# A change to a kernel

A Trainium2 kernel in Tile. Each change is traced through the code before it is run; then its result is given, and at the end why.

## The inputs

From the reference program:

~~~python
D_MODEL = 2048
BATCH = 1
SEQ = 128
DEPTH = 2
DEC_BATCH = 1
DEC_SEQ = 256
PAST_LEN = 128
GRID_W = 64
D_ATT = 1024
D_HY = 1024
D_MIX = D_ATT + D_HY
HEAD_DIM = 128
N_HEADS = D_ATT // HEAD_DIM
N_KV_HEADS = 4
GROUP = N_HEADS // N_KV_HEADS
D_KV = N_KV_HEADS * HEAD_DIM
Q_BLOCK = 128
ROPE_THETA = 10000.0
ROPE_PAIRS_AXIS = HEAD_DIM // 4
SHORT_CONV = 3
POS_BANDS = 16
POS_EMB = 1 + 2 * POS_BANDS
FILT_HID = 64
DECAY_TARGET = 1e-2
FAST_DECAY_PCT = 0.3
SLOW_DECAY_PCT = 1.5
DECAY_SHIFT = 0.05
EPS = 1e-6
SPLIT_Q = D_ATT
SPLIT_K = SPLIT_Q + D_KV
SPLIT_V = SPLIT_K + D_KV
SPLIT_GA = SPLIT_V + D_ATT
SPLIT_HY = SPLIT_GA + 3 * D_HY
D_IN = SPLIT_HY + D_HY
kernel_name = "hymba_attn_hyena_prefix_dit_step"
_drawn_inputs = setup_inputs
def setup_inputs(seed: int = 0) -> dict:
    key = jax.random.key(seed)
    ks = jax.random.split(key, 26)
    def nrm(k, shape, s):
        return jax.random.normal(k, shape, jnp.float32) * s
    return {
        "x_prompt": nrm(ks[0], (BATCH, SEQ, D_MODEL), 1.0),
        "x_sample": nrm(ks[1], (DEC_BATCH, DEC_SEQ, D_MODEL), 1.0),
        "cache_k": nrm(ks[2], (DEC_BATCH, DEPTH, PAST_LEN, N_KV_HEADS, HEAD_DIM), 1.0),
        "cache_v": nrm(ks[3], (DEC_BATCH, DEPTH, PAST_LEN, N_KV_HEADS, HEAD_DIM), 1.0),
        "c": nrm(ks[4], (DEC_BATCH, D_MODEL), 1.0),
        "c_ctx": nrm(ks[5], (D_MODEL,), 1.0),
        "norm_g": 1.0 + nrm(ks[6], (DEPTH, D_MODEL), 0.1),
        "w_ada": nrm(ks[7], (DEPTH, D_MODEL, 3 * D_MODEL), 0.02),
        "b_ada": nrm(ks[8], (DEPTH, 3 * D_MODEL), 0.01),
        "w_in": nrm(ks[9], (DEPTH, D_MODEL, D_IN), D_MODEL ** -0.5),
        "q_norm_g": 1.0 + nrm(ks[10], (DEPTH, HEAD_DIM), 0.1),
        "k_norm_g": 1.0 + nrm(ks[11], (DEPTH, HEAD_DIM), 0.1),
        "conv_w": nrm(ks[12], (DEPTH, SHORT_CONV, 3 * D_HY), 0.5),
        "conv_b": nrm(ks[13], (DEPTH, 3 * D_HY), 0.02),
        "filt_w1": nrm(ks[14], (DEPTH, POS_EMB, FILT_HID), POS_EMB ** -0.5),
        "filt_b1": nrm(ks[15], (DEPTH, FILT_HID), 0.02),
        "filt_w2": nrm(ks[16], (DEPTH, FILT_HID, FILT_HID), FILT_HID ** -0.5),
        "filt_b2": nrm(ks[17], (DEPTH, FILT_HID), 0.02),
        "filt_w3": nrm(ks[18], (DEPTH, FILT_HID, 2 * D_HY), 0.02),
        "filt_freq": 1.0 + nrm(ks[19], (DEPTH, FILT_HID), 0.1),
        "hy_bias": nrm(ks[20], (DEPTH, D_HY), 0.1),
        "w_out": nrm(ks[21], (DEPTH, D_MIX, D_MODEL), D_MIX ** -0.5),
        "final_norm_g": 1.0 + nrm(ks[22], (D_MODEL,), 0.1),
    }
def setup_inputs(seed=0):
    import zlib
    import numpy as np
    out = dict(_drawn_inputs(seed))
    spreads = {}
    factors = {'cache_k': 3.094,
     'b_ada': 4.805,
     'q_norm_g': 8.0,
     'conv_b': 5.052,
     'filt_b1': 4.094,
     'filt_b2': 3.885}
    for name, (base, spread) in spreads.items():
        noise = np.random.default_rng([zlib.crc32(name.encode()), seed]).standard_normal(out[name].shape)
        drawn = base * np.exp(spread * noise) if base else spread * noise
        out[name] = __import__('jax').numpy.asarray(drawn.astype(out[name].dtype))
    for name, factor in factors.items():
        out[name] = (out[name] * factor).astype(out[name].dtype)
    return out
~~~

## The kernel

This version passes the check below. Parts that the changes do not touch are left out, as marked.

~~~python
import math
from contextlib import ExitStack
import numpy as np
import concourse.bass as bass
import concourse.tile as tile
from concourse import mybir
from concourse._compat import with_exitstack
F32 = mybir.dt.float32
F32R = mybir.dt.float32r
AF = mybir.ActivationFunctionType
ALU = mybir.AluOpType
AX = mybir.AxisListType
PSUM = bass.MemoryType.PSUM
DRAM = bass.MemoryType.DRAM
D = 2048
KT = 16
LAT = 256
CTX = 128
T = LAT + CTX
HD = 128
EPS = 1e-6
SCALE = 1.0 / math.sqrt(HD)
GRID_W = 64
NL = 2
RAWB = 8
PAB = 1
HOW = 'PMMMMMMMMMMMDDDD'
R_P = 4
BP = 15
R_PB = 0
R_PO = 0
OP = 1
SQ = 3
LB = 2
AH = 2
START = 'aaaaaaaaaaaaaaaaakaaaaqaaaakaaqaakaaqakq'
AB = 1
AB0 = 1
FIN = 0
MB = 0
EB = 0.8
W0, W1, W2, W3, W4 = 6, 8, 4, 24, 0
LP = 2
R_Q = [1, 1, 1, 3, 2, 2, 6, 6]
R_X0 = [4] * 8
R_X1 = [4] * 6 + [5] * 3 + [2, 0, 0, 0, 2, 4, 3]
R_G = [7, 5, 3, 3, 3, 4, 6, 6] + [7] * 7 + [0]
R_O = [5] + [6] * 14 + [0]
BUD = 2.0
V_C, V_BADA, V_NG, V_FG, V_CONV, V_QK, V_F = 0, 32, 128, 160, 176, 368, 624
V_W = 627
C_FL, C_IL, C_FC, C_IC, C_RC, C_RS, C_ID, C_TN = 0, 512, 768, 1024, 1280, 1408, 1664, 1792
C_W = 1795
INV2PI = 1.0 / (2.0 * math.pi)
MAGIC = 12582912.0
PI_A = 6.28125
PI_B = float(np.float32(2.0 * math.pi - 6.28125))
PI_B = float(np.frombuffer((np.frombuffer(np.float32(PI_B).tobytes(), np.uint32) & np.uint32(0xFFFFF000)).tobytes(), np.float32)[0])
PI_C = float(np.float32(2.0 * math.pi - 6.28125 - PI_B))
PI_CLAMP = 3.1415925
@with_exitstack
def step_kernel(ctx, tc, xT, vec, cst, delta, zfeat, fw, ada, wb, wc, wo, ck, cv, qk1, yT, nk, nv):
    nc = tc.nc
    pool = lambda name, bufs, **k: ctx.enter_context(tc.tile_pool(name=name, bufs=bufs, **k))
    one = pool("one", 1)
    rawp = pool("rawp", RAWB)
    hip = pool("hip", 3)
    lop = pool("lop", 3)
    tp = pool("tp", 3)
    xp = pool("xp", 3)
    sm = pool("sm", 4)
    accs_p = pool("accs_p", PAB)
    accp = pool("accp", 8, space=PSUM)
    adap = accp
    bgp = accp
    dram = pool("dram", 1, space=DRAM)
    XM = one.tile([128, KT, T], F32, name="XM")
    hh = one.tile([128, KT, T], F32R, name="hh")
    hl = one.tile([128, KT, T], F32R, name="hl")
    C = one.tile([128, C_W], F32, name="C")
    V = one.tile([128, V_W], F32, name="V")
    P1 = one.tile([128, 3072], F32, name="P1")
    P2 = one.tile([128, 4096], F32, name="P2")
    P3 = one.tile([128, 3072], F32, name="P3")
    P4 = one.tile([128, 2560], F32, name="P4")
    acc2 = one.tile([128, T], F32, name="acc2")
    rs = acc2
    scT = one.tile([128, KT, 32], F32, name="scT")
    ones = one.tile([128, 128], F32, name="ones")
    eps = one.tile([128, 1], F32, name="eps")
    mod = [one.tile([128, 48, 2], F32, name=f"mod{l}") for l in range(NL)]
    asc = [one.tile([128, KT, 2], F32, name=f"asc{l}") for l in range(NL)]
    Hd = [[dram.tile([128, 6, 512], F32, name=f"Hd{l}{h}") for h in range(2)] for l in range(NL)]
    x1d = dram.tile([KT, 128, T], F32, name="x1d")
    ident = C[:, C_ID:C_ID + 128]
    FL = C[:, C_FL:C_FL + 512].rearrange("p (s e f) -> p s e f", s=2, e=2)
    ILe = C[:, C_IL:C_IL + 256].rearrange("p (s t) -> p s t", s=2)
    FC = C[:, C_FC:C_FC + 256].rearrange("p (s f) -> p s f", s=2)
    IC = C[:, C_IC:C_IC + 256].rearrange("p (s t) -> p s t", s=2)
    ROPC = C[:, C_RC:C_RC + 128].rearrange("p (m i) -> p m i", m=2)
    ROPS = C[:, C_RS:C_RS + 256].rearrange("p (m d) -> p m d", m=2)
    BADA = V[:, V_BADA:V_BADA + 96].rearrange("p (l f) -> p l f", l=2)
    NG = V[:, V_NG:V_NG + 32].rearrange("p (l f) -> p l f", l=2)
    FG = V[:, V_FG:V_FG + 16]
    CONV = V[:, V_CONV:V_CONV + 192].rearrange("p (l f k) -> p l f k", l=2, k=4)
    QKG = V[:, V_QK:V_QK + 256].rearrange("p (s d) -> p s d", s=2)
    mm = nc.tensor.matmul
    SEG = ((0, LAT, 0), (LAT, T, 1))
    def bg_bank():
        return bgp.tile([128, 512], F32, name="bgb", tag="bk")
    def tt():
        return tp.tile([128, 512], F32, name="tt", tag="tt")
    units = []
    state = {"load": 0, "step": 0, "dq": 0}
    class Unit:
        def __init__(self, src, kind, **kw):
            self.src, self.kind, self.kw = src, kind, kw
            self.raw, self.nxt, self.dq = [None, None], None, 0
            self.pq, self.late, self.mid = 0, False, False
            self.hi, self.lo = [None, None], [None, None]
    def load_to(n):
        while state["load"] < min(n, 2 * len(units)):
            i, h = divmod(state["load"], 2)
            u = units[i]
            u.raw[h] = rawp.tile([128, 1024], F32, name="raw", tag="raw")
            nc.sync.dma_start(out=u.raw[h], in_=u.src[:, h * 1024:(h + 1) * 1024])
            if h == 1 and 4 <= i < 8:
                x_load(i - 4)
            state["load"] += 1
    def split(u, h):
        if u is None or u.kind == "ada" or u.hi[h] is not None:
            return
        hi = hip.tile([128, 1024], F32R, name="hi", tag="hi")
        lo = lop.tile([128, 1024], F32R, name="lo", tag="lo")
        src = u.raw[h]
        nc.scalar.copy(hi, src)
        nc.vector.tensor_tensor(lo, src, hi.bitcast(F32), ALU.subtract)
        u.hi[h], u.lo[h] = hi, lo
# ... lines 139 to 141 left out
    def add(fn, cost, after=0):
        bg.append((state["step"] + after, cost, fn))
    def run_urgent():
        now = [x for x in urgent if x[0] <= state["step"]]
        urgent[:] = [x for x in urgent if x[0] > state["step"]]
        for _, fn in now:
            fn()
    def run_fins():
        while fins and fins[0][0] <= state["step"]:
            fins.pop(0)[1]()
    def run_bg(budget):
        run_fins()
        run_urgent()
        run_hq()
        while bg and budget > 0 and bg[0][0] <= state["step"]:
            _, cost, fn = bg.pop(0)
            fn()
            budget -= cost
    def drain_bg():
        while fins:
            fins.pop(0)[1]()
        while urgent:
            urgent.sort(key=lambda x: x[0])
            urgent.pop(0)[1]()
        while bg:
            bg.pop(0)[2]()
    ada_bank = {}
    def ada_mm(u):
        l, ch, kc = u.kw["l"], u.kw["ch"], u.kw["kc"]
        if kc == 0:
            ada_bank[0] = adap.tile([128, 512], F32, name="adab", tag="bk")
        part = ada_bank[0]
        for t in range(4):
            mm(part[32 * t:32 * t + 32, :], scT[:, kc * 4 + t, :], u.raw[t // 2][:, (t % 2) * 512:(t % 2 + 1) * 512],
               start=(kc == 0), stop=(kc == 3))
        if kc == 3:
            sb = accs_p.tile([128, 512], F32, name="adsb", tag=f"pa{ch % 2}")
            nc.scalar.copy(sb, part)
            (fins if FIN else urgent).append((state["step"] + 1, lambda: ada_fin(l, ch, sb)))
    def ada_fin(l, ch, sb):
        if True:
            tb = bg_bank()
            for f in range(4):
                nc.tensor.transpose(tb[:, f * 128:(f + 1) * 128], sb[:, f * 128:(f + 1) * 128], ident)
            red = sm.tile([128, 4, 2], F32, name="red", tag="red")
            nc.vector.tensor_reduce(
                out=red, in_=tb.rearrange("p (f t w) -> p f w t", f=4, t=4)[:, :, 0:2, :], op=ALU.add, axis=AX.X)
            f0 = ch * 4
            nc.vector.tensor_tensor(mod[l][:, f0:f0 + 4, :], red,
                                    BADA[:, l, f0:f0 + 4].unsqueeze(2).to_broadcast([128, 4, 2]), ALU.add)
            if 4 <= ch < 8:
                scale_gain(l, f0)
            if l == 0 and ch < 8:
                ready(ch % 4)
    got, hq = [0] * 4, []
    def ready(j):
        got[j] += 1
        if got[j] == 3:
            for n, ks in enumerate(((0,), (1,), (2,), (3,)) if j < 3 else ((0, 1), (2, 3))):
                hq.append((state["step"] + n * (j < 3), j, [4 * j + k for k in ks]))
    def run_hq(j=-1):
        while hq and (hq[0][0] <= state["step"] or hq[0][1] <= j):
            make_h(0, hq.pop(0)[2])
    def have_rstd():
        rstd2()
        for j in range(4):
            ready(j)
    pacc = {}
    vq, pq = [], []
    def ada_acc(u):
        l, ch, kc, mix = u.kw["l"], u.kw["ch"], u.kw["kc"], u.kw["how"] == "M"
        if kc == 0:
            pacc[0] = {"left": 32}
        st = pacc[0]
        def done():
            st["left"] -= 1
            if st["left"] == 0:
                urgent.append((state["step"] + 1, lambda: ada_sum(l, ch, st)))
        def op(t, v):
            if v not in st:
                st[v] = accs_p.tile([128, 512], F32, name=f"pa{v}", tag=f"pa{v}")
            acc = st[v]
            w = u.raw[t // 2][:, (t % 2) * 512:(t % 2 + 1) * 512]
            k = kc * 4 + t
            sc = scT[:, k, v:v + 1]
            if v == 0 and mix:
                if k == 0:
                    nc.scalar.mul(acc, w, sc)
                else:
                    p = tt()
                    nc.scalar.mul(p, w, sc)
                    nc.gpsimd.tensor_tensor(acc, acc, p, ALU.add)
            elif k == 0:
                nc.vector.tensor_scalar(acc, w, sc, None, ALU.mult)
            else:
                nc.vector.scalar_tensor_tensor(out=acc, in0=w, scalar=sc, in1=acc, op0=ALU.mult, op1=ALU.add)
            done()
        for t in range(4):
            for v in range(2):
                (pq if v == 0 and mix else vq).append(lambda t=t, v=v: op(t, v))
    def run_q(q, n):
        for _ in range(n):
            q.pop(0)()
    def ada_sum(l, ch, acc):
        b = bg_bank()
        for v in range(2):
            for h in range(2):
                o = 64 * v + 32 * h
                mm(b[o:o + 32, 0:256], ones[:, 0:32], acc[v][:, h * 256:(h + 1) * 256], start=True, stop=True)
        sb = tt()
        nc.scalar.copy(sb[:, 0:256], b[:, 0:256])
        urgent.append((state["step"] + 1, lambda: ada_fin2(l, ch, sb)))
    def ada_fin2(l, ch, sb):
        tb = bg_bank()
        for f in range(2):
            nc.tensor.transpose(tb[:, f * 128:(f + 1) * 128], sb[:, f * 128:(f + 1) * 128], ident)
        f0 = ch * 4
        for v in range(2):
            nc.vector.tensor_tensor(
                mod[l][:, f0:f0 + 4, v].rearrange("p (h f) -> p h f", h=2),
                tb[:, 0:256].rearrange("p (f v h w) -> p v h f w", f=2, v=2, h=2)[:, v, :, :, 0],
                BADA[:, l, f0:f0 + 4].rearrange("p (h f) -> p h f", h=2), ALU.add)
        if 4 <= ch < 8:
            scale_gain(l, f0)
    def scale_gain(l, f0):
        k0 = f0 - 16
        nc.vector.scalar_tensor_tensor(
            out=asc[l][:, k0:k0 + 4, :], in0=mod[l][:, f0:f0 + 4, :], scalar=1.0,
            in1=NG[:, l, k0:k0 + 4].unsqueeze(2).to_broadcast([128, 4, 2]), op0=ALU.add, op1=ALU.mult)
    def sumsq(kt):
        sq = tt()
        nc.scalar.activation(sq[:, :T], XM[:, kt, :], AF.Square)
        if kt == 0:
            nc.vector.tensor_copy(acc2, sq[:, :T])
        elif kt < KT - 1:
            (nc.vector if kt > 13 or state["step"] < 30 else nc.gpsimd).tensor_tensor(acc2, acc2, sq[:, :T], ALU.add)
        else:
            rsb[1] = sq
    rsb = {}
    def rstd1():
        sq = rsb[1]
        b = bg_bank()
        for m in range(3):
            for n, a in enumerate((acc2, sq)):
                mm(b[:, m:m + 1], a[:, m * 128:(m + 1) * 128], ones[:, 0:1], start=(n == 0), stop=(n == 1))
        r = sm.tile([128, 3], F32, name="r", tag="r")
        nc.scalar.activation(r, b[:, 0:3], AF.Sqrt, bias=eps, scale=1.0 / D)
        nc.vector.reciprocal(r, r)
        dg = tt()
        nc.vector.tensor_tensor(dg[:, :T].rearrange("p (m t) -> p m t", m=3),
                                ident.unsqueeze(1).to_broadcast([128, 3, 128]),
                                r.unsqueeze(2).to_broadcast([128, 3, 128]), ALU.mult)
        rsb[1] = dg
    def rstd2():
        dg = rsb[1]
        b2 = bg_bank()
        mm(b2[:, :T], ones, dg[:, :T], start=True, stop=True)
        nc.scalar.copy(rs, b2[:, :T])
        rsb[0] = b2
    def make_h(l, kts):
        ts = []
        for kt in kts:
            t = tt()
            ts.append(t)
            r = rsb[0] if kt < 2 else rs
            for a, b, v in SEG:
                nc.vector.scalar_tensor_tensor(out=t[:, a:b], in0=XM[:, kt, a:b], scalar=asc[l][:, kt, v:v + 1],
                                               in1=r[:, a:b], op0=ALU.mult, op1=ALU.mult)
        for kt, t in zip(kts, ts):
            for a, b, v in SEG:
                nc.scalar.activation(hh[:, kt, a:b], t[:, a:b], AF.Identity, bias=mod[l][:, kt, v:v + 1])
        for kt, t in zip(kts, ts):
            for a, b, v in SEG:
                nc.vector.scalar_tensor_tensor(out=hl[:, kt, a:b], in0=t[:, a:b], scalar=mod[l][:, kt, v:v + 1],
                                               in1=hh[:, kt, a:b].bitcast(F32), op0=ALU.add, op1=ALU.subtract)
    def split_mix(kt):
        nc.scalar.copy(hh[:, kt, :], XM[:, kt, :])
        nc.vector.tensor_tensor(hl[:, kt, :], XM[:, kt, :], hh[:, kt, :].bitcast(F32), ALU.subtract)
    def sin_of(out, x):
        k = tt()
        nc.vector.tensor_scalar(k[:, :T], x, INV2PI, MAGIC, ALU.mult, ALU.add)
        nc.vector.tensor_scalar(k[:, :T], k[:, :T], MAGIC, None, ALU.subtract)
        for c in (PI_A, PI_B, PI_C):
            nc.vector.scalar_tensor_tensor(out=x, in0=k[:, :T], scalar=-c, in1=x, op0=ALU.mult, op1=ALU.add)
        nc.vector.tensor_scalar(x, x, PI_CLAMP, -PI_CLAMP, ALU.min, ALU.max)
        nc.scalar.activation(out, x, AF.Sin)
    w3 = [hip.tile([128, 1024], F32, name=f"w3{i}", tag="hi") for i in range(2)]
    fs = lop.tile([128, 640], F32, name="fs", tag="lo")
    fz, fw1, fw2 = fs[:33, 0:T], fs[:33, 384:512], fs[:, 512:640]
    hrow = [P1[0:1, 2048:2560], P1[0:1, 1024:1536]]
    hd1, hd2, fx = P1[:, 1024:1024 + T], P1[:, 1536:1536 + T], P1[:, 2048:2048 + T]
    dl = P1[:, 0:1024]
    win = P2[:, 0:3072].rearrange("p (t c) -> p t c", t=3)
    w3s, w3d = P3[:, 0:1024], P3[:, 1024:2048]
    def ffn(n):
        bias, fr = V[:, V_F + n:V_F + n + 1], V[:, V_F + 2:V_F + 3]
        lhsT, rhs, out = ((fw1, fz, hd1), (fw2, hd1, hd2))[n]
        b = bg_bank()
        mm(b[:, :T], lhsT, rhs, start=True, stop=True)
        nc.vector.tensor_scalar(fx, b[:, :T], bias, fr, ALU.add, ALU.mult)
        sin_of(out, fx)
    def warm(n):
        b = bg_bank()
        for _ in range(n):
            mm(b[:, 0:128], ones, ones, start=True, stop=True)
    def ffn_load():
        nc.vector.memset(fw2, 0.0)
        nc.sync.dma_start(out=fz, in_=zfeat)
        nc.sync.dma_start(out=fw1, in_=fw[0:33, 0:128])
        for l in range(NL):
            nc.sync.dma_start(out=fw2[64 * l:64 * l + 64, 64 * l:64 * l + 64],
                              in_=fw[33 + 64 * l:33 + 64 * l + 64, 0:64])
    def load_hrow(l, hf):
        nc.gpsimd.dma_start(out=hrow[hf], in_=fw[289:290, (2 * l + hf) * 512:(2 * l + hf + 1) * 512])
    def filt_prep():
        for hf in range(2):
            load_hrow(0, hf)
        for t in range(3):
            nc.scalar.activation(win[:, t, :], dl, AF.Exp, scale=C[:, C_TN + t:C_TN + t + 1])
        nc.vector.tensor_tensor(w3s, w3[0], w3[1], ALU.add)
        nc.vector.tensor_tensor(w3d, w3[0], w3[1], ALU.subtract)
        for t in range(3):
            nc.vector.tensor_scalar(win[:, t, :], win[:, t, :], 0.05, None, ALU.add)
# ... lines 365 to 367 left out
    def filt_h(l, hf, t, s):
        b = bg_bank()
        w = w3s if s == 0 else w3d
        pr = slice(64 * l, 64 * l + 64)
        mm(b, hd2[pr, t * 128:(t + 1) * 128], w[pr, hf * 512:(hf + 1) * 512], start=True, stop=True)
        dst = pieces[hf][t * 2 + s]
        nc.vector.tensor_tensor(dst, b, win[:, t, hf * 512:(hf + 1) * 512], ALU.mult)
        if s == 0 and t != 1:
            nc.vector.tensor_tensor(dst[0:1, :], dst[0:1, :], hrow[hf], ALU.add)
            if t == 2 and l == 0:
                load_hrow(1, hf)
        hsd[hf, t, s] = dst
    def filt_H(l, hf, s):
        bs = [bg_bank() for _ in range(2)]
# ... lines 382 to 391 left out
    def filt_Hc(l, hf, s):
        b = bg_bank()
        mm(b, FC[:, s, :], hsd[hf, 2, s], start=True, stop=True)
        nc.scalar.mul(hsd[hf, 2, s], b, 1.0 / CTX)
        if l == 0:
            spill(l, hf, s, (2,))
    def spill(l, hf, s, ts):
        for t in ts:
            (nc.gpsimd if l == 0 else nc.sync).dma_start(out=Hd[l][hf][:, 2 * t + s, :], in_=pieces[hf][t * 2 + s])
    qT = P1.rearrange("p (h t) -> p h t", h=8)
    kT = P2[:, 0:2048].rearrange("p (h t) -> p h t", h=4)
    VV = P2[:, 2048:4096].rearrange("p (t c) -> p t c", t=4)
    def tr4(src, dst):
        b = bg_bank()
        for h in range(4):
            nc.tensor.transpose(b[:, h * 128:(h + 1) * 128], src[:, h * 128:(h + 1) * 128], ident)
        nc.scalar.copy(dst, b.rearrange("p (h t) -> p h t", h=4))
    def qk_norm(l, g, m):
        isk = g == 2
        R = P4 if isk else P3
        r = R[:, m * 512:(m + 1) * 512]
        sq = tt()
        nc.scalar.activation(sq, r, AF.Square)
        ss = sm.tile([128, 4], F32, name="ss", tag="ss")
        nc.vector.tensor_reduce(out=ss, in_=sq.rearrange("p (h d) -> p h d", h=4), op=ALU.add, axis=AX.X)
        nc.vector.tensor_scalar(ss, ss, 1.0 / HD, EPS, ALU.mult, ALU.add)
        nc.scalar.activation(ss, ss, AF.Sqrt)
        nc.vector.reciprocal(ss, ss)
        r3 = r.rearrange("p (h d) -> p h d", h=4)
        for h in range(4):
            nc.vector.scalar_tensor_tensor(out=r3[:, h, :], in0=r3[:, h, :], scalar=ss[:, h:h + 1],
                                           in1=QKG[:, 1 if isk else 0, :], op0=ALU.mult, op1=ALU.mult)
        src = r
        if m < 2:
            o = R[:, 1536 + m * 512:1536 + (m + 1) * 512]
            sw = tt()
            o4 = o.rearrange("p (h i two) -> p h i two", h=4, two=2)
            c2 = ROPC[:, m, :].unsqueeze(1).unsqueeze(3).to_broadcast([128, 4, 64, 2])
            s2 = ROPS[:, m, :].rearrange("p (i two) -> p i two", two=2)
            r4 = r.rearrange("p (h i two) -> p h i two", h=4, two=2)
            nc.vector.tensor_tensor(o4, r4, c2, ALU.mult)
            w4 = sw.rearrange("p (h i two) -> p h i two", h=4, two=2)
            for e in range(2):
                nc.vector.tensor_tensor(w4[:, :, :, e], r4[:, :, :, 1 - e],
                                        s2[:, :, e].unsqueeze(1).to_broadcast([128, 4, 64]), ALU.mult)
            nc.vector.tensor_tensor(o, o, sw, ALU.add)
            src = o
# ... lines 439 to 446 left out
    def v_evac(l, m, bank):
        t = m if m < 2 else 3
        nc.scalar.copy(VV[:, t, :], bank)
        if m == 2:
            nc.gpsimd.dma_start(out=nv[l], in_=VV[:, 3, :])
    def load_cache(l):
        t = tt()
        nc.gpsimd.dma_start(out=t, in_=ck[l])
        nc.gpsimd.dma_start(out=VV[:, 2, :], in_=cv[l])
        return t
    turn = {"p": 0, "pt": 0}
    def prob():
        turn["p"] = (turn["p"] + 1) % 2
        return P4[:, turn["p"] * 384:(turn["p"] + 1) * 384]
    def probT():
        turn["pt"] = (turn["pt"] + 1) % 2
        return P4[:, 768 + turn["pt"] * 768:768 + (turn["pt"] + 1) * 768].rearrange("p (k t) -> p k t", k=3)
    def softmax(b, n, p):
        mx = sm.tile([128, 1], F32, name="mx", tag="mx")
        nc.vector.reduce_max(mx, b[:, :n], axis=AX.X)
        nc.vector.tensor_scalar(mx, mx, -SCALE, None, ALU.mult)
        z = sm.tile([128, 1], F32, name="z", tag="z")
        nc.scalar.activation(p, b[:, :n], AF.Exp, bias=mx, scale=SCALE, accum_out=z)
        nc.vector.reciprocal(z, z)
        nc.scalar.mul(p, p, z)
    def att_lat(h):
        kv = h // 2
        st = {}
        def s1():
            st["p"] = []
            for qb in range(2):
                b = bg_bank()
                mm(b[:, :384], qT[:, h, qb * 128:(qb + 1) * 128], kT[:, kv, 0:384], start=True, stop=True)
                p = prob()
                softmax(b, 384, p)
                st["p"].append(p)
        def s2():
            pt = probT()
            for qb in range(2):
                b = bg_bank()
                for k in range(3):
                    nc.tensor.transpose(b[:, k * 128:(k + 1) * 128], st["p"][qb][:, k * 128:(k + 1) * 128], ident)
                nc.scalar.copy(pt[:, :, qb * 128:(qb + 1) * 128], b[:, :384].rearrange("p (k t) -> p k t", k=3))
            st["pt"] = pt
        def s3():
            b = bg_bank()
            for k in range(3):
                mm(b[:, :256], VV[:, k, kv * 128:(kv + 1) * 128], st["pt"][:, k, :], start=(k == 0), stop=(k == 2))
            nc.scalar.copy(XM[:, h, :LAT], b[:, :256])
        return s1, s2, s3
    def att_ctx(kv):
        st = {}
        def s1():
            st["p"] = []
            for i in range(2):
                b = bg_bank()
                mm(b[:, :128], qT[:, 2 * kv + i, 256:384], kT[:, kv, 384:512], start=True, stop=True)
                p = prob()
                softmax(b, 128, p[:, :128])
                st["p"].append(p)
        def s2():
            pt = probT()
            b = bg_bank()
            for i in range(2):
                nc.tensor.transpose(b[:, i * 128:(i + 1) * 128], st["p"][i][:, :128], ident)
            nc.scalar.copy(pt[:, 0, :], b[:, :256])
            st["pt"] = pt
        def s3():
            b = bg_bank()
            mm(b[:, :256], VV[:, 3, kv * 128:(kv + 1) * 128], st["pt"][:, 0, :], start=True, stop=True)
            nc.scalar.copy(XM[:, 2 * kv:2 * kv + 2, LAT:T], b[:, :256].rearrange("p (h t) -> p h t", h=2))
        return s1, s2, s3
    def queue_attention():
        items = [att_lat(h) for h in range(8)] + [att_ctx(k) for k in range(4)]
        n = len(items)
        for j in range(n + 2):
            def go(j=j):
                if j >= 2:
                    items[j - 2][2]()
                if 1 <= j <= n:
                    items[j - 1][1]()
                if j < n:
                    items[j][0]()
            add(go, 3.2, j)
    zT = P3.rearrange("p (t c) -> p t c", t=3)
    Hh = P2[:, 0:3072].rearrange("p (j c) -> p j c", j=6)
    Y = P1.rearrange("p (j c) -> p j c", j=6)
    CS = [P4[:, 512 * i:512 * (i + 1)] for i in range(4)]
    def conv(l, f, bank, out):
        w = lambda k: CONV[:, l, f, k:k + 1]
        nc.scalar.activation(out, bank[:, :T], AF.Identity, bias=w(3), scale=w(1))
        for a, b, _ in SEG:
            for k, o, i in ((0, a + 1, a), (2, a, a + 1)):
                n = b - a - 1
                nc.vector.scalar_tensor_tensor(out=out[:, o:o + n], in0=bank[:, i:i + n], scalar=w(k),
                                               in1=out[:, o:o + n], op0=ALU.mult, op1=ALU.add)
    def z_transpose(i, z):
        b = bg_bank()
        for t in range(3):
            nc.tensor.transpose(b[:, t * 128:(t + 1) * 128], z[:, t * 128:(t + 1) * 128], ident)
        nc.scalar.copy(zT[:, :, i * 128:(i + 1) * 128], b[:, :384].rearrange("p (t c) -> p t c", t=3))
    def load_H(l, hf):
        nc.sync.dma_start(out=Hh, in_=Hd[l][hf])
    def cmul(yr, yi, c, s, re, g):
        t0, t1 = tt(), tt()
        nc.vector.tensor_tensor(yr, c, re, ALU.mult)
        nc.vector.tensor_tensor(t0, s, g, ALU.mult)
        nc.vector.tensor_tensor(yi, c, g, ALU.mult)
        nc.vector.tensor_tensor(t1, s, re, ALU.mult)
        nc.vector.tensor_tensor(yr, yr, t0, ALU.subtract)
        nc.vector.tensor_tensor(yi, yi, t1, ALU.add)
    def hy_fwd_ctx(hf):
        c = slice(hf * 512, (hf + 1) * 512)
        bs = [bg_bank() for _ in range(2)]
        for s in range(2):
            mm(bs[s], FC[:, s, :], zT[:, 2, c], start=True, stop=True)
        cmul(Y[:, 4, :], Y[:, 5, :], bs[0], bs[1], Hh[:, 4, :], Hh[:, 5, :])
    def hy_fwd_lat(hf):
        c = slice(hf * 512, (hf + 1) * 512)
        for s in range(2):
            bs = [bg_bank() for _ in range(2)]
            for e in range(2):
                mm(bs[e], FL[:, s, e, :], zT[:, e, c], start=True, stop=True)
            t = tt()
            nc.scalar.copy(t, bs[0])
            nc.vector.tensor_tensor(CS[2 * s], t, bs[1], ALU.add)
            if s == 0:
                nc.vector.tensor_tensor(CS[1], t, bs[1], ALU.subtract)
            else:
                nc.vector.scalar_tensor_tensor(out=CS[3], in0=t, scalar=-1.0, in1=bs[1], op0=ALU.mult, op1=ALU.add)
    def hy_mul(k):
        cmul(Y[:, 2 * k, :], Y[:, 2 * k + 1, :], CS[k], CS[2 + k], Hh[:, 2 * k, :], Hh[:, 2 * k + 1, :])
    def hy_fold():
        for r in range(2):
            nc.vector.tensor_tensor(CS[r], Y[:, r, :], Y[:, 2 + r, :], ALU.add)
            nc.vector.tensor_tensor(CS[2 + r], Y[:, r, :], Y[:, 2 + r, :], ALU.subtract)
    def hy_inv(hf, i):
        b = bg_bank()
        c = slice(i * 128, (i + 1) * 128)
        for e in range(2):
            o = b[:, e * 128:(e + 1) * 128]
            mm(o, CS[2 * e][:, c], FL[:, 0, 1, :] if e else ILe[:, 0, :], start=True, stop=False)
            mm(o, CS[3 - 2 * e][:, c], FL[:, 1, 1, :] if e else ILe[:, 1, :], start=False, stop=True)
        for s in range(2):
            mm(b[:, LAT:T], Y[:, 4 + s, c], IC[:, s, :], start=(s == 0), stop=(s == 1))
        f = 8 + hf * 4 + i
        xl = XM[:, f, :LAT].rearrange("p (i e) -> p i e", e=2)
        nc.vector.tensor_tensor(xl, xl, b[:, :LAT].rearrange("p (e i) -> p i e", e=2), ALU.mult)
        nc.vector.tensor_tensor(XM[:, f, LAT:], XM[:, f, LAT:], b[:, LAT:T], ALU.mult)
    accs = {}
    def b_mm(u):
        l, g, kc = u.kw["l"], u.kw["g"], u.kw["kc"]
        if kc == 0:
            accs[g] = [accp.tile([128, 512], F32, name="acc", tag="bk") for _ in range(3)]
# ... lines 601 to 614 left out
    def b_evac(u):
        l, g, kc = u.kw["l"], u.kw["g"], u.kw["kc"]
        if kc != 3:
            return
        for m in range(3):
            if g == 3:
                v_evac(l, m, accs[g][m])
            else:
                nc.scalar.copy((P4 if g == 2 else P3)[:, m * 512:(m + 1) * 512], accs[g][m])
                urgent.append((state["step"] + m, lambda m=m: qk_norm(l, g, m)))
    def a_mm(u):
        b = accp.tile([128, 512], F32, name="acc", tag="bk")
        u.bank = b
        for h in range(2):
            for k in range(8):
                kt = h * 8 + k
                wh = u.hi[h][:, k * 128:(k + 1) * 128]
                wl = u.lo[h][:, k * 128:(k + 1) * 128]
                mm(b[:, :T], wh, hh[:, kt, :], start=(kt == 0), stop=False)
                mm(b[:, :T], wh, hl[:, kt, :], start=False, stop=False)
                mm(b[:, :T], wl, hh[:, kt, :], start=False, stop=(kt == 15))
    x1c = {}
    def a_evac(u):
# ... lines 638 to 642 left out
        elif f >= 32:
            s = tt()
            nc.scalar.activation(s[:, :T], b[:, :T], AF.Silu)
            nc.vector.tensor_tensor(XM[:, f - 24, :], XM[:, f - 24, :], s[:, :T], ALU.mult)
        else:
            i, part = (f - 8) % 8, (f - 8) // 8
            if part == 0:
                conv(l, f - 8, b, XM[:, 8 + i, :])
            elif part == 1:
                x1c[i] = xp.tile([128, T], F32, name="x1c", tag="xz")
                conv(l, f - 8, b, x1c[i])
            else:
                z = xp.tile([128, T], F32, name="z", tag="xz")
                conv(l, f - 8, b, z)
                zz = xp.tile([128, T], F32, name="zz", tag="xz")
                nc.vector.tensor_tensor(zz[:, :LAT].rearrange("p (e i) -> p i e", e=2),
                                        z[:, :LAT].rearrange("p (i e) -> p i e", e=2),
                                        x1c[i][:, :LAT].rearrange("p (i e) -> p i e", e=2), ALU.mult)
                nc.vector.tensor_tensor(zz[:, LAT:], z[:, LAT:], x1c[i][:, LAT:], ALU.mult)
                urgent.append((state["step"] + 1, lambda: z_transpose(i, zz)))
                if i % 4 == 3:
                    hf = i // 4
                    add(lambda: load_H(l, hf), 0.0, 1)
                    add(lambda: hy_fwd_lat(hf), 3.4, 2)
                    add(lambda: hy_mul(0), 2.5, 3)
                    add(lambda: hy_mul(1), 2.5, 4)
                    add(lambda: hy_fwd_ctx(hf), 2.5, 5)
                    add(lambda: hy_fold(), 2.5, 6)
                    for c in range(4):
                        add(lambda c=c: hy_inv(hf, c), 1.3, 7)
    def load_xo(u):
        l, f = u.kw["l"], u.kw["f"]
        u.xo = xp.tile([128, T], F32, name="xo", tag="xz")
        nc.sync.dma_start(out=u.xo[:, :T], in_=xT[:, f, :] if l == 0 else x1d[f])
    def o_evac(u):
        l, f, b = u.kw["l"], u.kw["f"], u.bank
        for a, e, v in SEG:
            nc.vector.scalar_tensor_tensor(out=XM[:, f, a:e], in0=b[:, a:e], scalar=mod[l][:, 32 + f, v:v + 1],
                                           in1=u.xo[:, a:e], op0=ALU.mult, op1=ALU.add)
        sumsq(f)
        if f == 15:
            rstd1()
            rstd2()
        if l == 0:
            nc.gpsimd.dma_start(out=x1d[f], in_=XM[:, f, :])
    def final():
        for f in range(KT):
            nc.vector.scalar_tensor_tensor(out=XM[:, f, :], in0=XM[:, f, :], scalar=FG[:, f:f + 1],
                                           in1=rsb[0][:, :T] if f < 2 else rs, op0=ALU.mult, op1=ALU.mult)
            if f % 2 == 0 or f == KT - 1:
                f0 = max(f - 1, 0) if f < KT - 1 else f
                nc.sync.dma_start(out=yT[:, f0:f + 1, :], in_=XM[:, f0:f + 1, :])
    def ada_units(l, ch, n=0, how="P"):
        return [Unit(ada[l, ch, kc], "ada", l=l, ch=ch, kc=kc, n=n, how=how) for kc in range(4)]
    def k_unit(l, j):
        return Unit(wb[l, 2, j], "b", l=l, g=2, kc=j)
    def layer_units(l):
        us = []
        for g in (0, 1, 3)[1 - l:]:
            us += [Unit(wb[l, g, kc], "b", l=l, g=g, kc=kc) for kc in range(4)]
        fs = list(range(8, 16))
        for i in range(8):
            fs += [16 + i, 24 + i]
        fs += list(range(8)) + list(range(32, 40))
        us += [Unit(wc[l, f], "a", l=l, f=f) for f in fs]
        us += [Unit(wo[l, f], "o", l=l, f=f) for f in range(16)]
        return us
    def q_unit(l, j):
        return Unit(wb[l, 0, j], "b", l=l, g=0, kc=j)
    sc = [ada_units(0, 4 + j) for j in range(4)]
    sh = [ada_units(0, j) for j in range(4)]
    lists = {"a": [u for j in range(4) for u in sc[j] + sh[j]], "k": [k_unit(0, j) for j in range(4)],
             "q": [q_unit(0, j) for j in range(4)]}
    units += [lists[x].pop(0) for x in START]
    n_start = len(units) - 2
    chunks = [(0, ch) for ch in range(8, 12)] + [(1, ch) for ch in (4, 0, 5, 1, 6, 2, 7, 3)]
    rest = [u for n, (l, ch) in enumerate(chunks) for u in ada_units(l, ch, n, HOW[n])]
    gate1 = [u for ch in range(8, 12) for u in ada_units(1, ch, ch + 4, HOW[ch + 4])]
    l0 = layer_units(0)
    room = R_Q + R_X0 + R_X1 + R_G + R_O
    room_p = [R_P] * (32 + BP) + [R_PB] * (16 - BP) + [R_PO] * OP + [R_P] * (16 - OP)
    vb, pb, cur, left = [], [], None, 0
    for l, us, todo in ((0, l0, rest), (1, [k_unit(1, j) for j in range(4)] + layer_units(1), gate1)):
        for i, u in enumerate(us):
            units.append(u)
            if left == 0 and vb + pb:
                cur, left = min(vb + pb), 32
                u.late = True
            if left and i >= 8 * l:
                for q, n, a in ((vb, room[i - 8 * l], "dq"), (pb, room_p[i - 8 * l], "pq")):
                    k = 0
                    while k < n and q and q[0] == cur:
                        q.pop(0)
                        k += 1
                    setattr(u, a, k)
                    left -= k
            if todo and len(vb) <= LB and len(pb) <= LP and (l == 0 or i >= 12):
                how, n = todo[0].kw["how"], todo[0].kw["n"]
                if how != "P":
                    vb += [n] * (4 if how == "M" else 8)
                    pb += [n] * (4 if how == "M" else 0)
                units.append(todo.pop(0))
        assert not todo
        units += todo
    mains = [i for i, u in enumerate(units) if u.kind != "ada"]
    for a, b in zip(mains, mains[1:]):
        units[a].nxt = units[b]
    def start():
        nc.vector.memset(scT, 0.0)
        nc.vector.memset(ones, 1.0)
        nc.vector.memset(eps, EPS)
        ffn_load()
        nc.sync.dma_start(out=V, in_=vec)
# ... lines 756 to 764 left out
    def x_load(q):
        nc.sync.dma_start(out=XM[:, 4 * q:4 * q + 4, :], in_=xT[:, 4 * q:4 * q + 4, :])
    with tc.manual_schedule():
# ... lines 768 to 793 left out
        for i, u in enumerate(units):
# ... lines 795 to 800 left out
                def ahead(h0, h1, n):
                    for nu in units[i + 1:i + n]:
                        if nu.kind != "ada":
                            for h in range(h0, h1):
                                split(nu, h)
                            break
# ... lines 807 to 829 left out
            if u.kind == "o" and u.kw["f"] == SQ:
                w = sm.tile([128, 3], F32, name="r", tag="r")
# ... lines 832 to 837 left out
            if startup:
                run_urgent()
            if u.kind == "b" and l == 0 and u.kw["g"] in (0, 2):
                run_hq(u.kw["kc"])
            split(u, 0)
            split(u, 1)
            near = u.nxt is not None and u.nxt.raw[1] is not None
            if near:
                split(u.nxt, 0)
            {"b": b_mm, "a": a_mm, "o": a_mm}[u.kind](u)
            early = u.kind == "b" and u.kw["g"] == 2 and l == 1 and u.kw["kc"] < 3
            if early:
                k0 = 4 * u.kw["kc"] + 4
                make_h(l, [k0, k0 + 1])
            if near:
                split(u.nxt, 1)
            if not u.late:
                run_q(pq, (u.pq + 1) // 2)
            if early:
                make_h(l, [k0 + 2, k0 + 3])
            if u.kind == "a" and u.kw["f"] == 39:
                drain_bg()
                for kt in range(15):
                    split_mix(kt)
            {"b": b_evac, "a": a_evac, "o": o_evac}[u.kind](u)
            if u.kind == "a" and u.kw["f"] == 8:
                queue_attention()
            run_bg(EB if startup else 2.5)
            run_q(vq, u.dq)
            run_q(pq, u.pq if u.late else u.pq // 2)
        drain_bg()
        final()
PERM = np.concatenate([np.arange(0, LAT, 2), np.arange(1, LAT, 2)])
def shape_constants():
    c = np.zeros((128, C_W), np.float32)
    def dft(L):
        th = math.pi * (2 * np.arange(L) + 1) / (2 * L)
        a = np.arange(L)[:, None] * th[None, :]
        return np.cos(a), np.sin(a)
    fl = np.stack(dft(LAT))[:, :, :128].reshape(2, 128, 2, 128)
    c[:, C_FL:C_FL + 512] = fl.transpose(1, 0, 2, 3).reshape(128, 512)
    c[:, C_IL:C_IL + 256] = fl[:, :, 0, :].transpose(2, 0, 1).reshape(128, 256)
# ... lines 880 to 907 left out
def kernel(**inputs):
# ... lines 909 to 942 left out
    args = {k: nc.dram_tensor(f"in_{k}", a.shape, mybir.dt.from_np(a.dtype), kind="ExternalInput").ap()
            for k, a in arrs.items()}
    args.update({k: nc.dram_tensor(f"out_{k}", s, F32, kind="ExternalOutput").ap() for k, s in outs.items()})
# ... lines 946 to 952 left out
~~~

## The check

Each version is built for the chip and then run in the instruction-level simulator with its race detector on. The run must end, and the outputs must be finite and agree with the reference within bounds. A version can fail by a data race, a semaphore race, a deadlock, NaN or inf, wrong values, a read of memory that it has not written, or a refusal by the build. The simulator fills memory that was never written with NaN and refuses most reads of bytes that still belong to an earlier tile. Tile gives a tile its slot at its first write; tiles of one tag take their slots in the order in which the code first writes them, while other ready work may be reordered; a deadlock over slots is found when the kernel is built.

## Change 1, to the kernel above

~~~diff
--- before.py
+++ after.py
@@ -22,16 +22,12 @@
 SCALE = 1.0 / math.sqrt(HD)
 GRID_W = 64
 NL = 2
-RAWB = 8
+RAWB = 6
+SPB = 4
 PAB = 1
-HOW = 'PMMMMMMMMMMMDDDD'
-R_P = 4
-BP = 15
-R_PB = 0
-R_PO = 0
-OP = 1
+HOW = 'PPDDPDPDPDPDDDDD'
 SQ = 3
-LB = 2
+LB = 6
 AH = 2
 START = 'aaaaaaaaaaaaaaaaakaaaaqaaaakaaqaakaaqakq'
 AB = 1
@@ -40,12 +36,11 @@
 MB = 0
 EB = 0.8
 W0, W1, W2, W3, W4 = 6, 8, 4, 24, 0
-LP = 2
-R_Q = [1, 1, 1, 3, 2, 2, 6, 6]
-R_X0 = [4] * 8
-R_X1 = [4] * 6 + [5] * 3 + [2, 0, 0, 0, 2, 4, 3]
-R_G = [7, 5, 3, 3, 3, 4, 6, 6] + [7] * 7 + [0]
-R_O = [5] + [6] * 14 + [0]
+R_Q = [0, 0, 4, 6, 1, 1, 4, 6]
+R_X0 = [6, 3, 3, 3, 3, 3, 3, 3]
+R_X1 = [3, 3, 3, 3, 3, 5, 4, 4, 4, 5, 0, 0, 0, 0, 1, 2]
+R_G = [2, 6, 2, 1, 1, 1, 2, 4, 4, 6, 6, 6, 6, 6, 6, 6]
+R_O = [0] + [5] * 14 + [0]
 BUD = 2.0
 V_C, V_BADA, V_NG, V_FG, V_CONV, V_QK, V_F = 0, 32, 128, 160, 176, 368, 624
 V_W = 627
@@ -64,8 +59,8 @@
     pool = lambda name, bufs, **k: ctx.enter_context(tc.tile_pool(name=name, bufs=bufs, **k))
     one = pool("one", 1)
     rawp = pool("rawp", RAWB)
-    hip = pool("hip", 3)
-    lop = pool("lop", 3)
+    hip = pool("hip", SPB)
+    lop = pool("lop", SPB)
     tp = pool("tp", 3)
     xp = pool("xp", 3)
     sm = pool("sm", 4)
@@ -116,7 +111,7 @@
         def __init__(self, src, kind, **kw):
             self.src, self.kind, self.kw = src, kind, kw
             self.raw, self.nxt, self.dq = [None, None], None, 0
-            self.pq, self.late, self.mid = 0, False, False
+            self.mid = False
             self.hi, self.lo = [None, None], [None, None]
     def load_to(n):
         while state["load"] < min(n, 2 * len(units)):
@@ -175,7 +170,7 @@
             mm(part[32 * t:32 * t + 32, :], scT[:, kc * 4 + t, :], u.raw[t // 2][:, (t % 2) * 512:(t % 2 + 1) * 512],
                start=(kc == 0), stop=(kc == 3))
         if kc == 3:
-            sb = accs_p.tile([128, 512], F32, name="adsb", tag=f"pa{ch % 2}")
+            sb = tt()
             nc.scalar.copy(sb, part)
             (fins if FIN else urgent).append((state["step"] + 1, lambda: ada_fin(l, ch, sb)))
     def ada_fin(l, ch, sb):
@@ -207,9 +202,9 @@
         for j in range(4):
             ready(j)
     pacc = {}
-    vq, pq = [], []
+    vq = []
     def ada_acc(u):
-        l, ch, kc, mix = u.kw["l"], u.kw["ch"], u.kw["kc"], u.kw["how"] == "M"
+        l, ch, kc = u.kw["l"], u.kw["ch"], u.kw["kc"]
         if kc == 0:
             pacc[0] = {"left": 32}
         st = pacc[0]
@@ -224,21 +219,14 @@
             w = u.raw[t // 2][:, (t % 2) * 512:(t % 2 + 1) * 512]
             k = kc * 4 + t
             sc = scT[:, k, v:v + 1]
-            if v == 0 and mix:
-                if k == 0:
-                    nc.scalar.mul(acc, w, sc)
-                else:
-                    p = tt()
-                    nc.scalar.mul(p, w, sc)
-                    nc.gpsimd.tensor_tensor(acc, acc, p, ALU.add)
-            elif k == 0:
+            if k == 0:
                 nc.vector.tensor_scalar(acc, w, sc, None, ALU.mult)
             else:
                 nc.vector.scalar_tensor_tensor(out=acc, in0=w, scalar=sc, in1=acc, op0=ALU.mult, op1=ALU.add)
             done()
         for t in range(4):
             for v in range(2):
-                (pq if v == 0 and mix else vq).append(lambda t=t, v=v: op(t, v))
+                vq.append(lambda t=t, v=v: op(t, v))
     def run_q(q, n):
         for _ in range(n):
             q.pop(0)()
@@ -274,7 +262,7 @@
         if kt == 0:
             nc.vector.tensor_copy(acc2, sq[:, :T])
         elif kt < KT - 1:
-            (nc.vector if kt > 13 or state["step"] < 30 else nc.gpsimd).tensor_tensor(acc2, acc2, sq[:, :T], ALU.add)
+            nc.vector.tensor_tensor(acc2, acc2, sq[:, :T], ALU.add)
         else:
             rsb[1] = sq
     rsb = {}
@@ -304,16 +292,14 @@
             t = tt()
             ts.append(t)
             r = rsb[0] if kt < 2 else rs
-            for a, b, v in SEG:
-                nc.vector.scalar_tensor_tensor(out=t[:, a:b], in0=XM[:, kt, a:b], scalar=asc[l][:, kt, v:v + 1],
-                                               in1=r[:, a:b], op0=ALU.mult, op1=ALU.mult)
+            nc.vector.tensor_tensor(t[:, :T], XM[:, kt, :], r[:, :T], ALU.mult)
         for kt, t in zip(kts, ts):
             for a, b, v in SEG:
-                nc.scalar.activation(hh[:, kt, a:b], t[:, a:b], AF.Identity, bias=mod[l][:, kt, v:v + 1])
+                nc.scalar.activation(t[:, a:b], t[:, a:b], AF.Identity, bias=mod[l][:, kt, v:v + 1],
+                                     scale=asc[l][:, kt, v:v + 1])
+            nc.scalar.copy(hh[:, kt, :], t[:, :T])
         for kt, t in zip(kts, ts):
-            for a, b, v in SEG:
-                nc.vector.scalar_tensor_tensor(out=hl[:, kt, a:b], in0=t[:, a:b], scalar=mod[l][:, kt, v:v + 1],
-                                               in1=hh[:, kt, a:b].bitcast(F32), op0=ALU.add, op1=ALU.subtract)
+            nc.vector.tensor_tensor(hl[:, kt, :], t[:, :T], hh[:, kt, :].bitcast(F32), ALU.subtract)
     def split_mix(kt):
         nc.scalar.copy(hh[:, kt, :], XM[:, kt, :])
         nc.vector.tensor_tensor(hl[:, kt, :], XM[:, kt, :], hh[:, kt, :].bitcast(F32), ALU.subtract)
@@ -414,13 +400,14 @@
         nc.scalar.activation(sq, r, AF.Square)
         ss = sm.tile([128, 4], F32, name="ss", tag="ss")
         nc.vector.tensor_reduce(out=ss, in_=sq.rearrange("p (h d) -> p h d", h=4), op=ALU.add, axis=AX.X)
-        nc.vector.tensor_scalar(ss, ss, 1.0 / HD, EPS, ALU.mult, ALU.add)
+        c = 1.0 if isk else 1.0 / (SCALE * SCALE)
+        nc.vector.tensor_scalar(ss, ss, c / HD, c * EPS, ALU.mult, ALU.add)
         nc.scalar.activation(ss, ss, AF.Sqrt)
         nc.vector.reciprocal(ss, ss)
         r3 = r.rearrange("p (h d) -> p h d", h=4)
         for h in range(4):
-            nc.vector.scalar_tensor_tensor(out=r3[:, h, :], in0=r3[:, h, :], scalar=ss[:, h:h + 1],
-                                           in1=QKG[:, 1 if isk else 0, :], op0=ALU.mult, op1=ALU.mult)
+            nc.scalar.mul(r3[:, h, :], r3[:, h, :], ss[:, h:h + 1])
+        nc.vector.tensor_tensor(r3, r3, QKG[:, 1 if isk else 0, :].unsqueeze(1).to_broadcast([128, 4, 128]), ALU.mult)
         src = r
         if m < 2:
             o = R[:, 1536 + m * 512:1536 + (m + 1) * 512]
@@ -463,10 +450,9 @@
         return P4[:, 768 + turn["pt"] * 768:768 + (turn["pt"] + 1) * 768].rearrange("p (k t) -> p k t", k=3)
     def softmax(b, n, p):
         mx = sm.tile([128, 1], F32, name="mx", tag="mx")
-        nc.vector.reduce_max(mx, b[:, :n], axis=AX.X)
-        nc.vector.tensor_scalar(mx, mx, -SCALE, None, ALU.mult)
+        nc.vector.tensor_reduce(out=mx, in_=b[:, :n], op=ALU.max, axis=AX.X, negate=True)
         z = sm.tile([128, 1], F32, name="z", tag="z")
-        nc.scalar.activation(p, b[:, :n], AF.Exp, bias=mx, scale=SCALE, accum_out=z)
+        nc.scalar.activation(p, b[:, :n], AF.Exp, bias=mx, accum_out=z)
         nc.vector.reciprocal(z, z)
         nc.scalar.mul(p, p, z)
     def att_lat(h):
@@ -543,24 +529,23 @@
     def z_transpose(i, z):
         b = bg_bank()
         for t in range(3):
-            nc.tensor.transpose(b[:, t * 128:(t + 1) * 128], z[:, t * 128:(t + 1) * 128], ident)
+            nc.tensor.transpose(b[:, t * 128:(t + 1) * 128], z[:, t:LAT:2] if t < 2 else z[:, LAT:T], ident)
         nc.scalar.copy(zT[:, :, i * 128:(i + 1) * 128], b[:, :384].rearrange("p (t c) -> p t c", t=3))
     def load_H(l, hf):
         nc.sync.dma_start(out=Hh, in_=Hd[l][hf])
-    def cmul(yr, yi, c, s, re, g):
-        t0, t1 = tt(), tt()
-        nc.vector.tensor_tensor(yr, c, re, ALU.mult)
-        nc.vector.tensor_tensor(t0, s, g, ALU.mult)
-        nc.vector.tensor_tensor(yi, c, g, ALU.mult)
-        nc.vector.tensor_tensor(t1, s, re, ALU.mult)
-        nc.vector.tensor_tensor(yr, yr, t0, ALU.subtract)
-        nc.vector.tensor_tensor(yi, yi, t1, ALU.add)
+    sx = P2[:, 3072:4096].rearrange("p (j c) -> p j c", j=2)
+    def cmul(k, c, s):
+        y, h = Y[:, 2 * k:2 * k + 2, :], Hh[:, 2 * k:2 * k + 2, :]
+        nc.vector.tensor_tensor(y, c.unsqueeze(1).to_broadcast([128, 2, 512]), h, ALU.mult)
+        nc.vector.tensor_tensor(sx, s.unsqueeze(1).to_broadcast([128, 2, 512]), h, ALU.mult)
+        nc.vector.tensor_tensor(y[:, 0, :], y[:, 0, :], sx[:, 1, :], ALU.subtract)
+        nc.vector.tensor_tensor(y[:, 1, :], y[:, 1, :], sx[:, 0, :], ALU.add)
     def hy_fwd_ctx(hf):
         c = slice(hf * 512, (hf + 1) * 512)
         bs = [bg_bank() for _ in range(2)]
         for s in range(2):
             mm(bs[s], FC[:, s, :], zT[:, 2, c], start=True, stop=True)
-        cmul(Y[:, 4, :], Y[:, 5, :], bs[0], bs[1], Hh[:, 4, :], Hh[:, 5, :])
+        cmul(2, bs[0], bs[1])
     def hy_fwd_lat(hf):
         c = slice(hf * 512, (hf + 1) * 512)
         for s in range(2):
@@ -575,11 +560,10 @@
             else:
                 nc.vector.scalar_tensor_tensor(out=CS[3], in0=t, scalar=-1.0, in1=bs[1], op0=ALU.mult, op1=ALU.add)
     def hy_mul(k):
-        cmul(Y[:, 2 * k, :], Y[:, 2 * k + 1, :], CS[k], CS[2 + k], Hh[:, 2 * k, :], Hh[:, 2 * k + 1, :])
+        cmul(k, CS[k], CS[2 + k])
     def hy_fold():
-        for r in range(2):
-            nc.vector.tensor_tensor(CS[r], Y[:, r, :], Y[:, 2 + r, :], ALU.add)
-            nc.vector.tensor_tensor(CS[2 + r], Y[:, r, :], Y[:, 2 + r, :], ALU.subtract)
+        for r, op in enumerate((ALU.add, ALU.subtract)):
+            nc.vector.tensor_tensor(P4[:, 1024 * r:1024 * (r + 1)], P1[:, 0:1024], P1[:, 1024:2048], op)
     def hy_inv(hf, i):
         b = bg_bank()
         c = slice(i * 128, (i + 1) * 128)
@@ -655,10 +639,7 @@
                 z = xp.tile([128, T], F32, name="z", tag="xz")
                 conv(l, f - 8, b, z)
                 zz = xp.tile([128, T], F32, name="zz", tag="xz")
-                nc.vector.tensor_tensor(zz[:, :LAT].rearrange("p (e i) -> p i e", e=2),
-                                        z[:, :LAT].rearrange("p (i e) -> p i e", e=2),
-                                        x1c[i][:, :LAT].rearrange("p (i e) -> p i e", e=2), ALU.mult)
-                nc.vector.tensor_tensor(zz[:, LAT:], z[:, LAT:], x1c[i][:, LAT:], ALU.mult)
+                nc.vector.tensor_tensor(zz, z, x1c[i], ALU.mult)
                 urgent.append((state["step"] + 1, lambda: z_transpose(i, zz)))
                 if i % 4 == 3:
                     hf = i // 4
@@ -720,30 +701,27 @@
     gate1 = [u for ch in range(8, 12) for u in ada_units(1, ch, ch + 4, HOW[ch + 4])]
     l0 = layer_units(0)
     room = R_Q + R_X0 + R_X1 + R_G + R_O
-    room_p = [R_P] * (32 + BP) + [R_PB] * (16 - BP) + [R_PO] * OP + [R_P] * (16 - OP)
-    vb, pb, cur, left = [], [], None, 0
-    for l, us, todo in ((0, l0, rest), (1, [k_unit(1, j) for j in range(4)] + layer_units(1), gate1)):
+    def plan(l, us, todo, first):
+        by_pe = [u for u in todo if u.kw["how"] == "P"]
+        by_dve = [u for u in todo if u.kw["how"] == "D"]
+        queue = []
         for i, u in enumerate(us):
             units.append(u)
-            if left == 0 and vb + pb:
-                cur, left = min(vb + pb), 32
-                u.late = True
-            if left and i >= 8 * l:
-                for q, n, a in ((vb, room[i - 8 * l], "dq"), (pb, room_p[i - 8 * l], "pq")):
-                    k = 0
-                    while k < n and q and q[0] == cur:
-                        q.pop(0)
-                        k += 1
-                    setattr(u, a, k)
-                    left -= k
-            if todo and len(vb) <= LB and len(pb) <= LP and (l == 0 or i >= 12):
-                how, n = todo[0].kw["how"], todo[0].kw["n"]
-                if how != "P":
-                    vb += [n] * (4 if how == "M" else 8)
-                    pb += [n] * (4 if how == "M" else 0)
-                units.append(todo.pop(0))
-        assert not todo
-        units += todo
+            if queue and i >= 8 * l:
+                cur = queue[0]
+                while u.dq < room[i - 8 * l] and queue and queue[0] == cur:
+                    queue.pop(0)
+                    u.dq += 1
+            if i < first:
+                continue
+            if by_dve and len(queue) <= LB:
+                queue += [by_dve[0].kw["n"]] * 8
+                units.append(by_dve.pop(0))
+            elif by_pe:
+                units.append(by_pe.pop(0))
+        assert not by_pe and not by_dve and not queue, (len(by_pe), len(by_dve), len(queue))
+    plan(0, l0, rest, 0)
+    plan(1, [k_unit(1, j) for j in range(4)] + layer_units(1), gate1, 12)
     mains = [i for i, u in enumerate(units) if u.kind != "ada"]
     for a, b in zip(mains, mains[1:]):
         units[a].nxt = units[b]
@@ -851,8 +829,6 @@
                 make_h(l, [k0, k0 + 1])
             if near:
                 split(u.nxt, 1)
-            if not u.late:
-                run_q(pq, (u.pq + 1) // 2)
             if early:
                 make_h(l, [k0 + 2, k0 + 3])
             if u.kind == "a" and u.kw["f"] == 39:
@@ -864,7 +840,6 @@
                 queue_attention()
             run_bg(EB if startup else 2.5)
             run_q(vq, u.dq)
-            run_q(pq, u.pq if u.late else u.pq // 2)
         drain_bg()
         final()
 PERM = np.concatenate([np.arange(0, LAT, 2), np.arange(1, LAT, 2)])
~~~

### Trace

1. Hunks in order.
- Constants: `RAWB` 8→6, `SPB` 4, `HOW` becomes P/D only, `LB` 6, new room lists.
- `hip`/`lop` go from 3 to 4 bufs; `Unit` loses `pq`, `late`.
- `ada_mm`: `sb` moves from tags `pa0/pa1` to tag `tt` (3 slots).
- `ada_acc`, `sumsq`: all adds on VectorE.
- `make_h`, `qk_norm`, `softmax`: arithmetic reordered; SCALE folded into the q norm; `negate=True`.
- `z_transpose`: strided input; `zz` is a plain product.
- `cmul`: new scratch `sx` in `P2`; `hy_fold` in two wide ops.
- `plan` replaces the unit interleaving; `pq` calls go.

2. Space. Raw loses 2×4 KiB; `hi` and `lo` gain 4 KiB each. Net zero.

3. `plan` for layer 0. `HOW[0:12]` = P P D D P D P D P D P D: 6 P chunks (24 units), 6 D chunks (n=2,3,5,7,9,11; 24 units, 192 ops). `l0` has 8+32+16 = 56 units; `room` has 8+8+16+16+16 = 64 entries, so layer 0 uses indices 0..55 and layer 1 (4+12+32+16 = 64 units) uses i−8 ≤ 55. Indices are in range. Queue length q after each unit (D or P appended):
- i0 D(8), i1 P, i2 pop4→4 D(12), i3 →6 D(14), i4 13 P, i5 12 P, i6 8 P, i7 →2 D(10), i8 →4 D n3 (12).
- i9 9 P, i10 pop limited to n2: remaining n2 after i8 is 4, i9 leaves 1, i10 pops 1 →8 P; i11 5 D(13), i12 10 P, i13 7 P, i14 4 D(12), i15 9 P, i16 6 D(14; 4th n3), i17 11 P, i18 8 P, i19 5 D n5 (13), i20 10 P, i21 pops 2 →8 P, i22 4 D(12), i23 8 P, i24 4 D(12), i25 7 P, i26..29 room 0: P ×4, i30 6 D(14), i31 12 P.
- P count so far: i1,4,5,6,9,10,12,13,15,17,18,20,21,23,25 (15), 26–29 (19), 31 (20). i32 10 P, i33 4 D n7 (12), i34 pops 2→10 P, i35 pops 1→9 P, i36 pops 1→8 P (24, last P).
- i37 7, i38 5 D(13), i39 9, i40 5 D(13), i41 7, i42 1 D(9), i43 3 D n9 (11), i44 pops 3→8, i45 2 D(10), i46 4 D(12), i47 6 D(14), i48 room `R_O[0]`=0.

4. A count to resolve: in layer 0 the units are 8 b-units (g=1,3), then 32 a-units, then 16 o-units, so i=40..55 are o-units while `room[40..55]` is the second half of `R_G` and the first half of `R_O`. The slice `(0, 1, 3)[1 - l:]` gives g=1,3 for l=0: 8 units. `fs` = 8 + 16 + 8 + 8 = 40 entries, not 32. Correction: `l0` has 8+40+16 = 64 units, matching `room`; layer 1 has 4+12+40+16 = 72, i−8 ≤ 63. The trace in step 3 stands. Continuing: i49 9, i50 4 D n11 (12), i51 pops 4→8, i52 3 D(11), i53 6 D(14), i54 9, i55 4 D(12), i56 7, i57 2, i58 0. The assert holds for layer 0. Layer 1: 16 D units, 128 ops, from i=12 (room index 4); the room from index 5 sums past 200, so 128 fits.

5. Raw slots. A D unit holds its first raw half until its fourth op has run, its second until its eighth. With q ≤ 14, at most two D units are held, four halves of six; the main unit splits its halves one at a time. Longest stretch of P units: i25–29 holds one D unit (7 ops left) while four P units pass, each needing two halves: 2+2 ≤ 6. How far `load_to` runs ahead is left out. Loads issue on the sync queue in unit order, and a freed slot comes from any release, so the held pair does not block by itself.

6. Late modulation. Chunk n11 is (1, ch 3); its last op runs at i58, `ada_sum` and `ada_fin2` follow one step each through `urgent`, before layer 1's `make_h` after i63. Layer-0 gates are n0..3: P n0 ends at i6, n1 at i13, D n3 at i21; first reader is `o_evac` at i48. Closed by those counts. P and D chunks now interleave, but `ada_bank[0]` serves only P and `pacc[0]` only D; `st` is captured per unit.

7. `sb = tt()` in `ada_mm`. Is `sb` held while three later `tt` tiles need slots? `sb` is written at step s; `ada_fin` is emitted through `urgent` at step s+1 or later. `run_bg` calls `run_urgent` before `run_hq`, and `if startup: run_urgent()` precedes `run_hq(kc)`. In start-up `make_h` takes one or two tiles per call and reads them within the call, so `sb` plus two fits 3. `urgent` entries due at one step run in append order: `qk_norm` (`sq`, `sw`) releases `sq` before `sw`; `ada_sum`'s `sb` is a second held tile. `load_cache`'s `t` is held for a span set in omitted lines. Two held plus one transient fits; `cmul` no longer takes two. The ada branch of the loop is left out, so a third held tile is not shown.

8. `make_h`: old hh = round(x·asc·r + mod); new t = asc·(x·r)+mod, hh = round(t), hl = t − hh. Same value. Only `t[:, :T]` is written and read.

9. `qk_norm`: 1/sqrt((ms+EPS)/SCALE²) = SCALE/sqrt(ms+EPS), so q carries SCALE; k has c=1, so `nk` is unchanged. `softmax` uses exp(b − max) with the max negated. With `q_norm_g`×8 the max subtraction keeps exp ≤ 1 and z ≥ 1. On `negate` the Trainium skill does not say; it is a builder argument.

10. `z_transpose`: `z[:, t:LAT:2]` gives 128 even or odd columns, the same as the old (e i) layout. The stride is on the SBUF input, an element step within the partition; the PSUM output is contiguous fp32.

11. `cmul`: y0 = c·re − s·g, y1 = c·g + s·re, as before. For k=2, one PSUM input per op. `sx` = `P2[:, 3072:4096]` is `VV[:, 2:4]`, outside `Hh`. Is VV still needed? `load_H` already overwrites `kT` and `VV[:, 0:2]`; it is queued through `add` after the 14 attention items, and `bg` is popped in order, so `cmul` is emitted after the last `s3`. The next layer rewrites `VV[:, 2]` in `load_cache` and `VV[:, 3]` in `v_evac`. `pieces` is left out. Both are slices of tile `P2`, whose dependencies Tile tracks.

12. `hy_fold`: `P4[0:1024]` = CS0,CS1 = Y0+Y2, Y1+Y3; `P4[1024:2048]` = CS2,CS3 = differences. Identical.

13. Weighing. The arithmetic hunks are equivalent, and the plan closes. The riskiest new access is `sx` over `VV[:, 2:4]`, closed by the in-order `bg.pop(0)` behind attention. The remaining risk is a slot deadlock on `raw` (6) or `tt` (3), not shown by the printed lines. The forecast is a pass.

Verdict before the run: it passes the check (chance of passing: 62 in 100).

### Result

The version passed the check.

## Why change 1 passed

A near version read memory that it had not written, or went out of bounds:

~~~text
RuntimeError: Attempt to read data for sbuf tensor mod1_98 (id: 20) accessed memory that's uninitialized
~~~

From that version to this one:

~~~diff
--- before.py
+++ after.py
@@ -26,5 +26,5 @@
 SPB = 4
 PAB = 1
-HOW = 'PDDDDDDDPDPPDDDD'
+HOW = 'PPDDPDPDPDPDDDDD'
 SQ = 3
 LB = 6
@@ -37,9 +37,9 @@
 EB = 0.8
 W0, W1, W2, W3, W4 = 6, 8, 4, 24, 0
-R_Q = [4] * 8
-R_X0 = [4] * 8
-R_X1 = [4] * 16
-R_G = [6] * 16
-R_O = [6] * 16
+R_Q = [0, 0, 4, 6, 1, 1, 4, 6]
+R_X0 = [6, 3, 3, 3, 3, 3, 3, 3]
+R_X1 = [3, 3, 3, 3, 3, 5, 4, 4, 4, 5, 0, 0, 0, 0, 1, 2]
+R_G = [2, 6, 2, 1, 1, 1, 2, 4, 4, 6, 6, 6, 6, 6, 6, 6]
+R_O = [0] + [5] * 14 + [0]
 BUD = 2.0
 V_C, V_BADA, V_NG, V_FG, V_CONV, V_QK, V_F = 0, 32, 128, 160, 176, 368, 624
@@ -171,5 +171,5 @@
                start=(kc == 0), stop=(kc == 3))
         if kc == 3:
-            sb = accs_p.tile([128, 512], F32, name="adsb", tag=f"pa{ch % 2}")
+            sb = tt()
             nc.scalar.copy(sb, part)
             (fins if FIN else urgent).append((state["step"] + 1, lambda: ada_fin(l, ch, sb)))
@@ -702,21 +702,25 @@
     l0 = layer_units(0)
     room = R_Q + R_X0 + R_X1 + R_G + R_O
-    vb = []
-    for l, us, todo in ((0, l0, rest), (1, [k_unit(1, j) for j in range(4)] + layer_units(1), gate1)):
+    def plan(l, us, todo, first):
+        by_pe = [u for u in todo if u.kw["how"] == "P"]
+        by_dve = [u for u in todo if u.kw["how"] == "D"]
+        queue = []
         for i, u in enumerate(us):
             units.append(u)
-            if vb and i >= 8 * l:
-                cur = vb[0]
-                while u.dq < room[i - 8 * l] and vb and vb[0] == cur:
-                    vb.pop(0)
+            if queue and i >= 8 * l:
+                cur = queue[0]
+                while u.dq < room[i - 8 * l] and queue and queue[0] == cur:
+                    queue.pop(0)
                     u.dq += 1
-            if todo and len(vb) <= LB and (l == 0 or i >= 12):
-                how, n = todo[0].kw["how"], todo[0].kw["n"]
-                if how != "P":
-                    vb += [n] * 8
-                units.append(todo.pop(0))
-        u.dq += len(vb)
-        print("PLAN", l, len(vb), len(todo))
-        vb = []
+            if i < first:
+                continue
+            if by_dve and len(queue) <= LB:
+                queue += [by_dve[0].kw["n"]] * 8
+                units.append(by_dve.pop(0))
+            elif by_pe:
+                units.append(by_pe.pop(0))
+        assert not by_pe and not by_dve and not queue, (len(by_pe), len(by_dve), len(queue))
+    plan(0, l0, rest, 0)
+    plan(1, [k_unit(1, j) for j in range(4)] + layer_units(1), gate1, 12)
     mains = [i for i, u in enumerate(units) if u.kind != "ada"]
     for a, b in zip(mains, mains[1:]):
~~~

The fragile place is `plan`: every `ada` unit must enter `units`, or part of `mod[1]` is never written. The rule comes from the code.

The near version places `todo` strictly in order and only while `len(vb) <= LB`, so P units wait behind D units. By hand count (not run), its eight D chunks drain at 4 and then 6 ops per unit. The P chunk n=10 begins at i=61, and the 64 units of `l0` end with 5 units left in `todo`. Nothing appends them, and no assert stops the build.

The dropped units are kc=3 of chunk (1, 7) and all of chunk (1, 3). So `mod[1][:, 28:32]` and `mod[1][:, 12:16]` stay unwritten. The message names `mod1_98` but no reader. The reader is likely `bias=mod[l][:, kt, v:v + 1]` in `make_h` for kt 12..15.

Here `elif by_pe: units.append(by_pe.pop(0))` fills the steps where the queue is above `LB`, and `HOW` leaves six D chunks. The last P unit is placed at i=36 and the queue empties at i=58. In layer 1 it empties at i=54, before the first `o_evac` at i=56. `assert not by_pe and not by_dve and not queue` would stop the build on any leftover. The kernel before the change had `assert not todo`.

On a chip. No chip run of this version is shown, and a pass in the simulator leaves that open.

The trace in hindsight. Steps 3, 4 and 6 decided it. The queue counts recount correctly: last P unit at i36, queue empty at i58.

Step 3's "8+32+16 = 56 units" is false, and so is step 4's "i=40..55 are o-units". The count is 8+40+16 = 64, with o-units at i=48..63, as step 4 then corrected. Step 3's "indices 0..55" and its 64 units for layer 1 are false for the same reason: layer 1 has 72 units, and both layers reach `room` index 63. Step 5's "four P units" in i25–29 is a miscount; five are placed there.

Step 4 closed layer 1 on a room sum (213) only; the queue empties at i=54. Step 13 ranked `sx` as the riskiest access, while the near run points at the plan.

Steps 5, 6, 7 and 11 rested partly on left-out lines, and step 9 guessed on `negate`. The pass settles the `raw` and `tt` slot doubts for the build, and `negate` for the build and the simulator only.

To carry over. When a change rewrites the loop that interleaves deferred units into a fixed list of steps, run it to the last step. Confirm that every unit is placed or that an assert catches leftovers, and that each slice is written before its first reader.
